# A change to a kernel

A Trainium2 kernel in raw Bass. Each change is traced through the code before it is run; then its result is given, and at the end why.

## The inputs

From the reference program:

~~~python
D_MODEL = 1024
BATCH = 1
SEQ = 512
DEPTH = 2
N_A_LAYERS = DEPTH // 2
N_B_LAYERS = DEPTH - N_A_LAYERS
SB_HEADS = 16
SB_HEAD_DIM = D_MODEL // SB_HEADS
DIFF_HEAD_DIM = 64
DIFF_HEADS = D_MODEL // (2 * DIFF_HEAD_DIM)
DIFF_V_DIM = 2 * DIFF_HEAD_DIM
ROPE_THETA = 10000.0
Q_BLOCK = 128
EPS = 1e-6
kernel_name = "yoco_stickbreak_diffattn_hybrid"
_drawn_inputs = setup_inputs
def setup_inputs(seed: int = 0) -> dict:
    key = jax.random.key(seed)
    ks = jax.random.split(key, 16)
    d = D_MODEL
    s_in = d ** -0.5
    x = jax.random.normal(ks[0], (BATCH, SEQ, d), jnp.float32)
    positions = jnp.broadcast_to(jnp.arange(SEQ, dtype=jnp.int32)[None, :], (BATCH, SEQ))
    a_norm_g = 1.0 + 0.02 * jax.random.normal(ks[1], (N_A_LAYERS, d), jnp.float32)
    a_w_in = jax.random.normal(ks[2], (N_A_LAYERS, d, 4 * d), jnp.float32) * s_in
    a_w_out = jax.random.normal(ks[3], (N_A_LAYERS, d, d), jnp.float32) * s_in
    kv_norm_g = 1.0 + 0.02 * jax.random.normal(ks[4], (d,), jnp.float32)
    w_kv = jax.random.normal(ks[5], (d, 2 * d), jnp.float32) * s_in
    k_norm_g = 1.0 + 0.02 * jax.random.normal(ks[6], (DIFF_HEAD_DIM,), jnp.float32)
    b_norm_g = 1.0 + 0.02 * jax.random.normal(ks[7], (N_B_LAYERS, d), jnp.float32)
    b_w_in = jax.random.normal(ks[8], (N_B_LAYERS, d, 2 * d), jnp.float32) * s_in
    b_q_norm_g = 1.0 + 0.02 * jax.random.normal(ks[9], (N_B_LAYERS, DIFF_HEAD_DIM), jnp.float32)
    b_lambda = 0.1 * jax.random.normal(ks[10], (N_B_LAYERS, 4, DIFF_HEAD_DIM), jnp.float32)
    b_subln_g = 1.0 + 0.02 * jax.random.normal(ks[11], (N_B_LAYERS, DIFF_V_DIM), jnp.float32)
    b_w_out = jax.random.normal(ks[12], (N_B_LAYERS, d, d), jnp.float32) * s_in
    return {"x": x, "positions": positions, "a_norm_g": a_norm_g, "a_w_in": a_w_in,
            "a_w_out": a_w_out, "kv_norm_g": kv_norm_g, "w_kv": w_kv, "k_norm_g": k_norm_g,
            "b_norm_g": b_norm_g, "b_w_in": b_w_in, "b_q_norm_g": b_q_norm_g,
            "b_lambda": b_lambda, "b_subln_g": b_subln_g, "b_w_out": b_w_out}
def setup_inputs(seed=0):
    import zlib
    import numpy as np
    out = dict(_drawn_inputs(seed))
    spreads = {}
    factors = {'a_norm_g': 3.975,
     'kv_norm_g': 5.715,
     'k_norm_g': 7.019,
     'b_norm_g': 5.723,
     'b_q_norm_g': 7.319,
     'b_subln_g': 23.052}
    for name, (base, spread) in spreads.items():
        noise = np.random.default_rng([zlib.crc32(name.encode()), seed]).standard_normal(out[name].shape)
        drawn = base * np.exp(spread * noise) if base else spread * noise
        out[name] = __import__('jax').numpy.asarray(drawn.astype(out[name].dtype))
    for name, factor in factors.items():
        out[name] = (out[name] * factor).astype(out[name].dtype)
    return out
~~~

## The kernel

This version passes the check below. Parts that the changes do not touch are left out, as marked.

~~~python
import math
from contextlib import ExitStack
import numpy as np
import concourse.bass as bass
from concourse import mybir
P = 128
SEQ = 512
D = 1024
TT = SEQ // P
KT = D // P
DH = 64
EPS = 1e-6
THETA = 10000.0
LAM_INIT = 0.8 - 0.6 * math.exp(-0.3 * 1)
MASKED = -1e30
NO_SIGN = 0x7FFFFFFF
SCALE = 1.0 / math.sqrt(DH)
HALF = 512
F32 = mybir.dt.float32
F32R = mybir.dt.float32r
I32 = mybir.dt.int32
ACT = mybir.ActivationFunctionType
ALU = mybir.AluOpType
AX = mybir.AxisListType
STRIP = {0: (0, 512), 1: (512, 384), 3: (896, 128), 2: (1024, 256)}
QSTRIP = {i: STRIP[TT - 1 - i] for i in range(TT)}
BANKS = [(0, 512), (512, 512), (1024, 256)]
BANK_STRIPS = [[0], [1, 3], [2]]
CAUSAL = 1280
BANK_B = {(c, b): 2 * b + c for c in (0, 1) for b in range(3)}
RING_A, RING_B = 6, 4
G_V = 0
G_QK0 = 14
G_BODY = 20
G_GLAST = G_BODY + 6 * 7
G_OUT = G_GLAST + 2
N_A = G_OUT + 16
H_KV = N_A
H_Q0 = H_KV + 28
H_Q1 = H_KV + 34
H_BODY = H_KV + 36
H_GATES = H_BODY + 4 * 6
H_OUT = H_GATES + 4
N_ALL = H_OUT + 16
assert N_A == 80 and N_ALL == 160
def slot_of(g):
    return (g + 2) % RING_A if g < N_A else (g - N_A) % RING_B
def v_slab(n):
    return G_V + n + (4 if G_V + n >= G_QK0 else 0)
def kv_slab(n):
    return H_KV + n + (2 if H_KV + n >= H_Q0 else 0)
BUSY_A, BUSY_B = 30, 14
SPLITS_B = [(0, 0), (1, 0), (0, 1), (2, 0), (1, 1), (3, 0), (2, 1), (3, 1),
            *((k, to) for k in range(4, KT) for to in (0, 1))]
ACT_HI = [*(v_slab(n) for n in range(RING_A, 16)), *range(G_OUT + RING_A, G_OUT + 16),
          *(kv_slab(n) for n in range(RING_B, 32)), *range(H_OUT + RING_B, H_OUT + 16)]
R_A, R_B, R_K, R_Q0 = 1, 2, 3, 5
R_HEAD = R_Q0 + 1
OUT_BANK_A = [7, 6, 1, 2, 3, 4, 5, 0]
EARLY = RING_A
V_BY_ACT = 6
OUT_BANK_B = [6, 1, 3, 5, 2, 4, 0, 7]
def ring(g):
    return RING_A if g < N_A else RING_B
def loads_of(g):
    s = slot_of(g)
    n = sum(1 for x in range(min(g + 1, N_A)) if slot_of(x) == s)
    return n + sum(1 for x in range(N_A, g + 1) if slot_of(x) == s)
class Steps:
    def __init__(self, eng, sem):
        self.eng, self.sem, self.n, self.off = eng, sem, 0, 0
    def done(self, ins):
        ins.then_inc(self.sem, 1)
        self.n += 1
        return self.n
    def wait(self, n=None):
        self.eng.wait_ge(self.sem, self.off + (self.n if n is None else n))
    def link(self, ins):
        self.done(ins)
        self.wait()
    def enter(self, i, first, per):
        self.off, self.n0, self.per = (i - first) * per, self.n, per
    def leave(self, rounds):
        assert self.n - self.n0 == self.per, (self.n - self.n0, self.per)
        self.n, self.off = self.n0 + rounds * self.per, 0
def build(nc, x, positions, a_norm_g, a_w_in, a_w_out, kv_norm_g, w_kv, k_norm_g, b_norm_g,
# ... lines 87 to 91 left out
    def sb(name, shape, dt=F32, where=ctx):
        return where.enter_context(nc.sbuf_tensor(name, shape, dt))
    def sem(name):
        return ctx.enter_context(nc.semaphore(name))
    def cols(c0, n):
        return slice(c0, c0 + n)
    xs = sb("xs", [P, TT, D])
    h1_hi = sb("h1_hi", [P, KT, SEQ], F32R)
    h1_lo = sb("h1_lo", [P, KT, SEQ], F32R)
# ... lines 101 to 161 left out
    bank = ctx.enter_context(nc.psum_tensor("bank", [P, 8, 512], F32))
    banks, bank = bank, [bank[:, i, :] for i in range(8)]
# ... lines 164 to 198 left out
    s_pv = sem("block_output_ready")
# ... lines 200 to 205 left out
    s_si = sem("gate_silu")
# ... lines 207 to 231 left out
    s_oq = sem("output_squared")
    s_ot = sem("output_times_gate")
# ... lines 234 to 254 left out
    def split_no(n, k, to):
        return k + 1 if n == 0 else KT + 1 + SPLITS_B.index((k, to))
    def in_pe_order(m):
        return 2 * (m % 3) + m // 3
    def mean_cols(first, last):
        return (8 if last else 0), (8 if first else 12)
    def bulk_tile(eng, end, m):
        if m % TT == TT - 1:
            eng.wait_ge(s_wu, end)
        else:
            eng.wait_ge(s_mm, 3 * (m // TT) + m % TT + 1)
# ... lines 266 to 268 left out
        def slab(g, src, i=0, per=0):
            s, prior = slot_of(g), g - ring(g)
            if prior >= 0:
                sp_.wait_ge(s_w, i * per + (prior + 1))
            dst = w_raw[s][:, :]
            if len(src.shape) == 3:
                dst = dst.rearrange("p (a b) -> p a b", a=src.shape[1])
            sp_.dma_start(dst, src).then_inc(s_wl[s], 16)
        def block_slabs(g, w, c0, i=0, per=0):
            for kh in (0, 1):
                slab(g + kh, w[:, 4 * kh:4 * kh + 4, bass.ds(c0, P)], i, per)
        def bulk_slabs(g, w, c0, which=range(2 * KT)):
            for n in which:
                slab(g + n, w[:, n % KT, cols(c0 + n // KT * HALF, HALF)])
# ... lines 283 to 297 left out
        def swap_halves(n):
            sp_.wait_ge(s_qu, n)
            for c in range(4):
                o = 32 * (c ^ 1)
                sp_.dma_start(qrot[32 * c:32 * c + 32, :], qs[o:o + 32, :]).then_inc(s_qr, 16)
# ... lines 303 to 351 left out
        def waited():
            pool.sem_inc(s_pw, 1)
# ... lines 354 to 371 left out
        def values_a(p):
            src = v32[:, :, bass.ds(p * P, P)].rearrange("p j (a b) -> p j a b", a=2)
            pool.wait_ge(s_pv, p)
            split_v(src, va_parts[0], va_parts[1])
        def split_v(src, dhi, dlo):
            waited()
            st.link(nc.gpsimd.tensor_copy(dhi, src))
            waited()
            nc.gpsimd.tensor_tensor(dlo, src, dhi.bitcast(F32), ALU.subtract).then_inc(s_v, 1)
# ... lines 381 to 401 left out
        def key(h):
            pool.wait_ge(s_z, h * 6 + 48)
            split_v(k32[:, bass.ds(h, 1), :].rearrange("p a n -> p (a n)"), k_hi[:, :], k_lo[:, :])
        def value(h):
            pool.wait_ge(s_pv, h + KT)
            split_v(v32[:, :, bass.ds(h * P, P)], vb_hi[:, :, :], vb_lo[:, :, :])
# ... lines 408 to 446 left out
    def _(pe):
        def three(o, ahi, alo, bhi, blo, start=False, stop=False):
            pe.matmul(o, ahi, bhi, start=start, stop=False, skip_group_check=True)
            pe.matmul(o, ahi, blo, start=False, stop=False, skip_group_check=True)
            return pe.matmul(o, alo, bhi, start=False, stop=stop, skip_group_check=True)
        def slab_tiles(s):
            return [w[s][:, :].rearrange("p (a b) -> p a b", a=4) for w in (w_hi, w_lo)]
        def project(g, src_hi, src_lo, o, i=0, per=0, between=None):
            for kh in (0, 1):
                pe.wait_ge(s_w, i * per + (g + kh + 1))
                whi, wlo = slab_tiles(slot_of(g + kh))
                for kk in range(4):
                    k = 4 * kh + kk
                    mm = three(o, whi[:, kk, :], wlo[:, kk, :], src_hi[:, k, :], src_lo[:, k, :],
                               start=(k == 0), stop=(k == KT - 1))
                mm.then_inc(s_wu, 1)
                if kh == 0 and between:
                    between()
        def bulk_step(g, n0, k, src_hi, src_lo, freed=None, first=0, banks_of=range(8), tiles=range(TT)):
            pe.wait_ge(s_w, g + 1)
            whi, wlo = w_hi[slot_of(g)][:, :], w_lo[slot_of(g)][:, :]
            for t in tiles:
                if freed and k == 0 and n0 + t >= 6:
                    pe.wait_ge(freed, first + n0 + t - 5)
                mm = three(bank[(n0 + t) % 6 if freed else banks_of[n0 + t]][:, :], src_hi[:, k, cols(t * P, P)], src_lo[:, k, cols(t * P, P)],
                           whi, wlo, start=(k == 0), stop=(k == KT - 1))
                if t == TT - 1:
                    mm.then_inc(s_wu, 1)
                elif k == KT - 1:
                    mm.then_inc(s_mm, 1)
# ... lines 477 to 489 left out
        def keep_busy(m, n):
            for _ in range(n):
                pe.matmul(bank[2][:, 0:m.shape[-1]], ident_r[:, :], m, start=True, stop=True, skip_group_check=True)
# ... lines 493 to 508 left out
        def mask(o, c0, n, gap, m):
            if n == 1:
                pe.matmul(o[:, cols(c0, P)], ident_r[:, :], m[:, :], start=True, stop=False, skip_group_check=True)
            else:
                pe.matmul(o.rearrange("p (a b) -> p a b", b=P)[:, c0 // P:c0 // P + gap // P + 1:gap // P, :],
                          ident_r[:, :], m[:, :].unsqueeze(1).to_broadcast([P, 2, P]), start=True, stop=False,
                          skip_group_check=True)
        def scores_a(p, first=False):
            pe.wait_ge(s_qk, p * 2 + 2)
            if not first:
# ... lines 519 to 532 left out
        def suffix_sums(p, h):
            pe.wait_ge(s_sl, p * 6 + (3 * h + 3))
            for b in range(3):
                for j in BANK_STRIPS[b]:
                    for i in range(j, TT):
                        n = STRIP[i][1]
                        c = STRIP[j][0] - BANKS[b][0] + (i - j) * P
                        for part in (hi, lo):
                            mm = pe.matmul(bank[3 * h + b][:, cols(c, n)], (neg_tri if i == j else neg_one)[:, :],
                                           part[h][:, cols(STRIP[i][0], n)], start=False, stop=False,
                                           skip_group_check=True)
                mm.then_inc(s_t, 1)
        def attend_a(p, h, o=bank[7]):
            if h == 0:
                pe.wait_ge(s_v, p + 1)
            pe.wait_ge(s_al, p * 6 + (3 * h + 3))
            for j in range(TT):
                v = slice(DH * h, DH * h + P)
                seg = cols(*STRIP[j])
                mm = three(o[:, j * P:SEQ], va_hi[:, j, v], va_lo[:, j, v], hi[h][:, seg], lo[h][:, seg],
                           start=(h == 0 and j == 0), stop=(h == 1 and j == TT - 1))
            if h == 1:
                mm.then_inc(s_pv, 1)
        def pair(p, first=False, last=False):
            scores_a(p, first)
            if not first:
                attend_a(p - 1, 1)
            project(G_GLAST if last else G_BODY, h1_hi, h1_lo, bank[6][:, :], p, 0 if last else 6)
            if last:
                suffix_sums(p, 0)
# ... lines 563 to 569 left out
                return
            if not first:
                pe.wait_ge(s_og, p)
            project(G_BODY + 2, h1_hi, h1_lo, bank[7][:, :], p, 6, between=lambda: suffix_sums(p, 0))
            suffix_sums(p, 1)
            pe.wait_ge(s_gc, p + 1)
            pe.wait_ge(s_ga, p + 1)
            project(G_BODY + 4, h1_hi, h1_lo, bank[6][:, :], p, 6)
            pe.wait_ge(s_qk, p * 2 + 3)
            attend_a(p, 0)
        def early_tile(t):
            pe.wait_ge(s_o, EARLY)
            for k in range(EARLY):
                pe.wait_ge(s_w, G_OUT + k + 1)
                whi, wlo = w_hi[slot_of(G_OUT + k)][:, :], w_lo[slot_of(G_OUT + k)][:, :]
                three(bank[OUT_BANK_A[t]][:, :], h2_hi[:, k, cols(t * P, P)], h2_lo[:, k, cols(t * P, P)], whi, wlo,
                      start=(k == 0))
        pe.wait_ge(s_vk, V_BY_ACT)
        pe.wait_ge(s_vkd, 2)
        pair(0, first=True)
        with pe.Fori(1, KT - 1) as i:
            pair(i)
        pair(KT - 1, last=True)
        for k in range(EARLY):
            bulk_step(G_OUT + k, 0, k, h2_hi, h2_lo, banks_of=OUT_BANK_A, tiles=(2, 3))
# ... lines 595 to 598 left out
        pe.wait_ge(s_ah, 6 * KT)
        def project_out(g, n0, between):
            for half in (0, 1):
                for k in range(KT):
                    if half == 0:
                        pe.wait_ge(s_o, n0 + k + 1)
                    bulk_step(g + half * KT + k, half * TT, k, h2_hi, h2_lo)
                    if (half, k) in between:
                        between[half, k]()
        for k in range(KT):
            bulk_step(G_OUT + KT + k, TT, k, h2_hi, h2_lo, banks_of=OUT_BANK_A)
        pe.wait_ge(s_x2, TT)
        keep_busy(h2_hi[:, 0, :], BUSY_B)
        turn_input(0, 4, 1, 0)
        def turn_keys(n):
            pe.wait_ge(s_kr, n + 1)
            if n >= 2:
                pe.wait_ge(s_kc, n - 1)
            for hd in range(4):
                tr = pe.transpose(bank[6 + n % 2][:, cols(hd * P, P)], kc[:, n % 2, cols(hd * P, P)], ident[:, :])
            tr.then_inc(s_kt, 1)
        def sums(q=None, o=None):
            if q is not None:
                pe.wait_ge(s_qq, q + 1)
            if o is not None:
                pe.wait_ge(s_ot, o + 1)
            for i in range(TT):
                if q is not None:
                    mm = pe.matmul(bank[7][:, 2 * i:2 * i + 2], qsq[:, cols(i * P, P)], sel,
                                   start=(i == 0), stop=(i == TT - 1), skip_group_check=True)
                if o is not None:
                    mm = pe.matmul(bank[7][:, 8 + i:9 + i], osq[:, cols(i * P, P)], ones_c,
                                   start=(q is None and i == 0), stop=(i == TT - 1), skip_group_check=True)
            mm.then_inc(s_sum, 1)
        turn_after = {12: 0, 13: 1, 15: 2, 16: 3, 20: 4, 21: 5, 22: 6, 24: 7}
        for grp in range(4):
            for k in range(KT):
                if grp == 0:
                    pe.wait_ge(s_h, split_no(1, k, 0))
                elif k == 0:
                    pe.wait_ge(s_h, 3 * KT)
                if kv_slab(grp * KT + k) == H_Q0 + 2:
                    pe.wait_ge(s_kc, KT)
                    project(H_Q0, h1_hi, h1_lo, bank[6][:, :])
                bulk_step(kv_slab(grp * KT + k), 4 * grp, k, h2_hi, h2_lo, s_vk, V_BY_ACT)
                if kv_slab(grp * KT + k) == H_Q0 + 2:
                    sums(q=0)
                if grp == 0 and k < 4:
                    turn_input(k + 4, k + 5, 1, split_no(1, k, 1))
                if grp * KT + k in turn_after:
                    turn_keys(turn_after[grp * KT + k])
        def scores_b(h, first):
            pe.wait_ge(s_qk, h + (2 * KT + 1))
            pe.wait_ge(s_v, KT + 1 if first else h * 2 + KT)
            for c in (1, 0):
                for b in range(3):
                    if c == 0 and not first:
                        pe.wait_ge(s_al, h * 3 + (46 + b))
                    mask(bank[BANK_B[c, b]][:, :], (3 * P, 2 * P, P)[b], len(BANK_STRIPS[b]), P, mask_b)
            for b in range(3):
                for j in BANK_STRIPS[b]:
                    i = TT - 1 - j
                    at, n = STRIP[j][0] - BANKS[b][0], STRIP[j][1]
                    for step, (q, k) in enumerate(((q_hi, k_hi), (q_hi, k_lo), (q_lo, k_hi))):
                        for c in (0, 1):
                            rows = slice(DH * c, DH * c + DH)
                            mm = pe.matmul(bank[BANK_B[c, b]][:, cols(at, n)], q[rows, cols(i * P, P)],
                                           k[rows, 0:n], start=False, stop=False, skip_group_check=True)
                            if j == BANK_STRIPS[b][-1] and step == 2:
                                mm.then_inc(s_z, 1)
        def o_roots(h):
            pe.wait_ge(s_rb, h + 3)
            for i in range(TT):
                tr = pe.transpose(bank[7][:, cols(i * P, P)], means[:, 20 + i:21 + i].to_broadcast([P, P]),
                                  ident[:, :])
            tr.then_inc(s_or, 1)
        def turn_probs(h):
            pe.wait_ge(s_cm, h + 1)
            for b in range(3):
                for j in BANK_STRIPS[b]:
                    for i in range(j, TT):
                        c = STRIP[j][0] - BANKS[b][0] + (i - j) * P
                        tr = pe.transpose(bank[BANK_B[0, b]][:, cols(c, P)],
                                          pr[0][:, cols(QSTRIP[i][0] + j * P, P)], ident[:, :])
                tr.then_inc(s_tr, 1)
        def attend_b(h, values, o=bank[7]):
            pe.wait_ge(s_v, values)
            for j in range(TT):
                if j < 3:
                    pe.wait_ge(s_al, h * 3 + (48 + [1, 2, 3][j]))
                seg = cols(*STRIP[j])
                mm = three(o[:, j * P:SEQ], vb_hi[:, j, :], vb_lo[:, j, :], at_hi[:, seg], at_lo[:, seg],
                           start=(j == 0), stop=(j == TT - 1))
            mm.then_inc(s_pv, 1)
        def attend_before(h, n_before):
            if n_before == 2:
                pe.wait_ge(s_og, h + (KT - 1))
            else:
                pe.wait_ge(s_rq, R_HEAD)
            attend_b(h - 1, h * 2 + (KT + 1))
        def head(h, n_before):
            scores_b(h, n_before == 0)
            def roots():
                if n_before == 2:
                    o_roots(h - 2)
                elif not n_before:
                    pe.wait_ge(s_rq, R_Q0)
            def sum_and_turn():
                sums(h + 1, h - 1 if n_before else None)
                turn_probs(h)
            if n_before:
                pe.wait_ge(s_gc, h + KT)
                pe.wait_ge(s_ga, h + KT)
            else:
                pe.wait_ge(s_qcp, 2)
            project(H_BODY, h1_hi, h1_lo, bank[6][:, :], h, 4, between=roots)
            if n_before:
                attend_before(h, n_before)
            pe.wait_ge(s_qcp, h + 3)
            project(H_BODY + 2, h1_hi, h1_lo, bank[6][:, :], h, 4, between=sum_and_turn)
        def early_tile(t):
            for k in range(RING_B):
                pe.wait_ge(s_o, KT + k + 1)
                bulk_step(H_OUT + k, 0, k, h2_hi, h2_lo, banks_of=OUT_BANK_B, tiles=(t,))
        pe.wait_ge(s_qcp, 1)
        project(H_Q1, h1_hi, h1_lo, bank[6][:, :])
        pe.wait_ge(s_vk, V_BY_ACT + 16)
        head(0, 0)
        head(1, 1)
        with pe.Fori(2, KT - 2) as i:
            head(i, 2)
        h = KT - 2
        scores_b(h, False)
        pe.wait_ge(s_gc, h + KT)
        pe.wait_ge(s_ga, h + KT)
        project(H_GATES, h1_hi, h1_lo, bank[6][:, :], between=lambda: o_roots(h - 2))
        attend_before(h, 2)
        sums(h + 1, h - 1)
        pe.wait_ge(s_gc, h + KT + 1)
        pe.wait_ge(s_ga, h + KT + 1)
        project(H_GATES + 2, h1_hi, h1_lo, bank[6][:, :], between=lambda: turn_probs(h))
        scores_b(KT - 1, False)
        pe.wait_ge(s_gc, 2 * KT)
        pe.wait_ge(s_ga, 2 * KT)
        early_tile(0)
        o_roots(KT - 3)
        attend_before(KT - 1, 2)
        pe.wait_ge(s_pe, 8 * KT - 6)
        early_tile(1)
        sums(o=KT - 2)
        turn_probs(KT - 1)
        early_tile(2)
        attend_b(KT - 1, 3 * KT, bank[0])
        o_roots(KT - 2)
        early_tile(3)
        bulk_step(H_OUT + 4, 0, 4, h2_hi, h2_lo, banks_of=OUT_BANK_B)
        pe.wait_ge(s_og, 2 * KT - 1)
        sums(o=KT - 1)
        pe.wait_ge(s_o, 2 * KT - 2)
        bulk_step(H_OUT + 5, 0, 5, h2_hi, h2_lo, banks_of=OUT_BANK_B)
        o_roots(KT - 1)
        for k in (KT - 2, KT - 1):
# ... lines 761 to 765 left out
    def _(act):
        A = nc.scalar.activation
        def squares(n, t, half):
            if n == 0:
                act.wait_ge(s_x[t], 16)
            else:
                act.wait_ge(s_x2, half * TT + t + 1)
            A(v32[:, t, cols(half * HALF, HALF)], xs[:, t, cols(half * HALF, HALF)], ACT.Square,
              accum_out=ssx[:, half * TT + t:half * TT + t + 1]).then_inc(s_sq, 1)
        def norm_last_rows(n):
            act.wait_ge(s_rx, n + 1)
            for half in (0, 1):
                seg = cols(half * HALF, HALF)
                A(v32[:, TT - 1, seg], xs[:, TT - 1, seg], ACT.Copy, scale=rx[:, TT - 1:TT]).then_inc(s_xa, 1)
        def slab_hi(g):
            s = slot_of(g)
            act.wait_ge(s_wl[s], 16 * loads_of(g))
            act.wait_ge(s_wu, g - ring(g) + 1)
            A(w_hi[s][:, :], w_raw[s][:, :], ACT.Copy).then_inc(s_whia, 1)
        def root(src, dst, n, i=0, per=0):
            act.wait_ge(s_rq, i * per + n)
            A(dst, src, ACT.Ln).then_inc(s_rl, 1)
            act.wait_ge(s_rl, i * per + n)
            A(dst, dst, ACT.Exp, scale=-0.5).then_inc(s_ry, 1)
        def split_input(n, k, to):
            act.wait_ge(s_tp, n * KT + k + 1)
            if to:
                act.wait_ge(s_h, split_no(1, k, 0))
            g, dst = (0, h1_hi) if n == 0 else ((1, h2_hi), (2, h1_hi))[to]
            A(dst[:, k, :], bank[4 + k % 4][:, :], ACT.Copy, scale=gain[:, g, k:k + 1]).then_inc(s_hh, 1)
        nc.scalar.preload_act_table_set("natural_log_exp_and_others")
# ... lines 797 to 817 left out
        for k in range(KT):
# ... lines 819 to 821 left out
            if k >= 4:
                slab_hi(v_slab(RING_A + k - 4))
        def q_hi_a(used):
            act.wait_ge(s_wu, used)
            A(q_hi[:, :], bank[7][:, :], ACT.Copy, scale=SCALE).then_inc(s_qkh, 1)
        def k_hi_a(used):
            act.wait_ge(s_wu, used)
            A(k_hi[:, :], bank[6][:, :], ACT.Copy).then_inc(s_qkh, 1)
        def values_a(n):
            bulk_tile(act, v_slab((n // TT + 1) * KT - 1) + 1, n)
            A(v32[:, n % TT, cols(n // TT * HALF, HALF)], bank[n % 6][:, :], ACT.Copy).then_inc(s_vk, 1)
# ... lines 833 to 849 left out
        for n in (TT, TT + 2):
            values_a(n)
        def gate_copy(used):
            act.wait_ge(s_wu, used)
            A(g32[:, :], bank[6][:, :], ACT.Copy).then_inc(s_gc, 1)
        def gate_log(n):
            act.wait_ge(s_ga, n)
            A(ge[:, :], ge[:, :], ACT.Exp, scale=-1.0).then_inc(s_gx, 1)
            act.wait_ge(s_gx, n)
            A(ge[:, :], ge[:, :], ACT.Ln, bias=1.0).then_inc(s_gl, 1)
        def gate_exp(n):
            act.wait_ge(s_gs, n)
            A(ge[:, :], ge[:, :], ACT.Exp).then_inc(s_gg, 1)
        def gate_abs_a(n):
            A(ge[:, :], bank[6][:, :], ACT.Abs).then_inc(s_ga, 1)
        def pair(p, first=False, last=False):
            def ab(m):
                act.wait_ge(s_z, p * 6 + (in_pe_order(m) + 1))
                if not first:
                    act.wait_ge(s_al, p * 6 + (3 * (m // 3) - 3))
                A(ex[m // 3][:, cols(*BANKS[m % 3])], bank[m][:, 0:BANKS[m % 3][1]], ACT.Abs).then_inc(s_ab, 1)
            def e(m):
                seg = cols(*BANKS[m % 3])
                act.wait_ge(s_ab, p * 6 + (m + 1))
                A(ex[m // 3][:, seg], ex[m // 3][:, seg], ACT.Exp, scale=-1.0).then_inc(s_e1, 1)
            def l(m):
                seg = cols(*BANKS[m % 3])
                act.wait_ge(s_e1, p * 6 + (m + 1))
                A(ex[m // 3][:, seg], ex[m // 3][:, seg], ACT.Ln, bias=1.0).then_inc(s_ln, 1)
            def weights(h):
                for b in range(3):
                    act.wait_ge(s_t, p * 6 + (3 * h + b + 1))
                    A(ex[h][:, cols(*BANKS[b])], bank[3 * h + b][:, 0:BANKS[b][1]], ACT.Exp)
                for b in range(3):
                    A(hi[h][:, cols(*BANKS[b])], bank[3 * h + b][:, 0:BANKS[b][1]], ACT.Exp).then_inc(s_ah, 1)
# ... lines 885 to 912 left out
        pair(0, first=True)
        with act.Fori(1, KT - 1) as i:
            pair(i)
        pair(KT - 1, last=True)
        for g in range(G_OUT + RING_A, G_OUT + 14):
            slab_hi(g)
# ... lines 919 to 926 left out
        def bulk_copy(n):
            bulk_tile(act, kv_slab((n // TT + 1) * KT - 1) + 1, 4 * TT + n)
            dst = kraw if n < 8 else v32
            A(dst[:, n % TT, cols((n % 8) // TT * HALF, HALF)], bank[n % 6][:, :], ACT.Copy).then_inc(s_vk, 1)
        def keys_turned(n):
            act.wait_ge(s_kt, n + 1)
            A(k32[:, cols(4 * (n // TT), 4), cols(n % TT * P, P)],
              bank[6 + n % 2][:, :].rearrange("p (a b) -> p a b", a=4), ACT.Copy).then_inc(s_kc, 1)
        def key_square(n):
            if n >= 2:
                act.wait_ge(s_kred, n - 1)
            act.wait_ge(s_vk, V_BY_ACT + n + 1)
            A(ksq[:, n % 2, :], kraw[:, n % TT, cols(n // TT * HALF, HALF)], ACT.Square).then_inc(s_ksq, 1)
        def q_copy(n, used):
            act.wait_ge(s_wu, used)
            act.wait_ge(s_qct, n - 1)
            act.wait_ge(s_qq, n - 1)
            A(q32[:, :], bank[6][:, :], ACT.Copy).then_inc(s_qcp, 1)
        def q_square(n):
            act.wait_ge(s_qcp, n)
            act.wait_ge(s_sum, n - 1)
            A(qsq[:, :], q32[:, :], ACT.Square).then_inc(s_qq, 1)
        def q_round(h):
            act.wait_ge(s_q32, h + 1)
            A(q_hi[:, :], qc[:, :], ACT.Copy).then_inc(s_qkh, 1)
        def kv_hi(*ns):
            for n in ns:
                slab_hi(kv_slab(n))
        for k, to in SPLITS_B:
            split_input(1, k, to)
            if k >= 4 and to:
                kv_hi(k)
        kv_hi(8, 9, 10)
# ... lines 960 to 981 left out
        root(tiny[:, 0:32], tiny[:, 32:64], R_K + 1)
        kv_hi(21, 22, 23, 24)
        keys_turned(4)
        kv_hi(25)
        keys_turned(5)
        kv_hi(26)
        keys_turned(6)
        for n in range(8, 12):
            bulk_copy(n)
        kv_hi(27)
        keys_turned(7)
        kv_hi(28, 29)
        act.wait_ge(s_wu, H_Q0 + 2)
        A(q32[:, :], bank[6][:, :], ACT.Copy).then_inc(s_qcp, 1)
        act.wait_ge(s_qcp, 1)
        A(qsq[:, :], q32[:, :], ACT.Square).then_inc(s_qq, 1)
        kv_hi(30, 31)
        q_round(0)
        root(means[:, 0:8], means[:, 12:20], R_Q0)
        for n in range(12, 16):
            bulk_copy(n)
        def gate_parts(h, used):
            act.wait_ge(s_si, h + KT)
            gate_copy(used)
            gate_abs_a(h + (KT + 1))
            gate_log(h + (KT + 1))
        def head(h, first=False, gate=None, q_used=None, q_next=True, later=None):
            if gate is not None:
                gate_parts(h - 1, gate)
            elif later is not None and h == KT - 1:
                gate_parts(h, later)
            for b, strips in enumerate(((3,), (2, 0), (1,))):
                act.wait_ge(s_nb, h * 3 + (b + 1))
                for i in strips:
                    for c in (0, 1):
                        at, w = QSTRIP[i]
                        A(pr[c][:, cols(at, w)], bank[BANK_B[c, b]][:, cols(at - BANKS[b][0], w)], ACT.Exp,
                          bias=tiny[:, 8 + 2 * i + c:9 + 2 * i + c], scale=means[:, 12 + 2 * i + c:13 + 2 * i + c],
                          accum_out=tiny[:, 16 + 2 * i + c:17 + 2 * i + c]).then_inc(s_pe, 1)
                if b == 0 and q_next:
                    q_square(h + 2)
                if b == 1 and gate is not None:
                    gate_exp(h + KT)
            if q_used is not None:
                q_copy(h + 3, q_used)
            if later is not None and h == KT - 2:
                gate_parts(h, later)
            if q_next:
                act.wait_ge(s_z, h * 6 + 54)
                q_round(h + 1)
            if not first:
                output_square(h - 1)
            if later is not None and h == KT - 1:
                gate_exp(h + KT + 1)
            c0, c1 = mean_cols(first, not q_next)
            root(means[:, c0:c1], means[:, 12 + c0:12 + c1], R_HEAD, h, 1)
            for b in range(3):
                act.wait_ge(s_tr, h * 3 + (b + 1))
                A(at_hi[:, cols(*BANKS[b])], bank[BANK_B[0, b]][:, 0:BANKS[b][1]], ACT.Copy).then_inc(s_ah, 1)
            if later is not None and h == KT - 2:
                gate_exp(h + KT + 1)
        def output_square(h, o=bank[7]):
            act.wait_ge(s_pv, h + (KT + 1))
            A(osq[:, :], o[:, :], ACT.Square).then_inc(s_oq, 1)
        q_copy(2, H_Q1 + 2)
        head(0, first=True, q_used=H_BODY + 2)
        with act.Fori(1, KT - 2) as i:
            head(i, gate=i * 4 + H_BODY, q_used=i * 4 + (H_BODY + 2))
        head(KT - 2, gate=H_GATES, later=H_GATES + 2)
        head(KT - 1, q_next=False, later=H_GATES + 4)
        output_square(KT - 1, bank[0])
        slab_hi(H_OUT + 4)
        slab_hi(H_OUT + 5)
# ... lines 1055 to 1058 left out
    def _(dve):
        st = Steps(dve, s_ds)
        V = nc.vector
        TS, TTN, STT = V.tensor_scalar, V.tensor_tensor, V.scalar_tensor_tensor
        def newton(ms, y, tmp, dst, n):
            dve.wait_ge(s_ry, n)
            st.link(TTN(tmp, y, y, ALU.mult))
            st.link(STT(out=tmp, in0=ms, scalar=-0.5, op0=ALU.mult, in1=tmp, op1=ALU.mult))
            return STT(out=dst, in0=tmp, scalar=1.5, op0=ALU.add, in1=y, op1=ALU.mult)
# ... lines 1068 to 1073 left out
        def norm_rows(n):
            dve.wait_ge(s_sq, 8 * n + 8)
            st.link(TTN(tiny[:, 0:4], ssx[:, 0:4], ssx[:, 4:8], ALU.add))
            TS(tiny[:, 0:4], tiny[:, 0:4], 1.0 / D, EPS, ALU.mult, ALU.add).then_inc(s_rq, 1)
            newton(tiny[:, 0:4], tiny[:, 4:8], tiny[:, 8:12], rx, R_A + n).then_inc(s_rx, 1)
            dve.wait_ge(s_rx, n + 1)
            for half in (0, 1):
                seg = cols(half * HALF, HALF)
                for t in range(TT - 1):
                    TS(v32[:, t, seg], xs[:, t, seg], rx[:, t:t + 1], None, ALU.mult).then_inc(s_xn, 1)
        def split_input(n, k, to):
            dve.wait_ge(s_hh, split_no(n, k, to))
            g, dhi, dlo = (0, h1_hi, h1_lo) if n == 0 else ((1, h2_hi, h2_lo), (2, h1_hi, h1_lo))[to]
            STT(out=dlo[:, k, :], in0=bank[4 + k % 4][:, :], scalar=gain[:, g, k:k + 1], op0=ALU.mult,
                in1=dhi[:, k, :].bitcast(F32), op1=ALU.subtract).then_inc(s_h, 1)
# ... lines 1089 to 1091 left out
        def q_lo_a(n):
            dve.wait_ge(s_qkh, n)
            STT(out=q_lo[:, :], in0=bank[7][:, :], scalar=SCALE, op0=ALU.mult, in1=q_hi[:, :].bitcast(F32),
                op1=ALU.subtract).then_inc(s_qk, 1)
        def k_lo_a(n):
            dve.wait_ge(s_qkh, n)
            TTN(k_lo[:, :], bank[6][:, :], k_hi[:, :].bitcast(F32), ALU.subtract).then_inc(s_qk, 1)
        def gate_abs(n):
            dve.wait_ge(s_gc, n)
            TS(ge[:, :].bitcast(I32), g32[:, :].bitcast(I32), NO_SIGN, None, ALU.bitwise_and).then_inc(s_ga, 1)
        def gate_log(n):
            dve.wait_ge(s_gl, n)
            STT(out=ge[:, :], in0=g32[:, :], scalar=0.0, op0=ALU.min, in1=ge[:, :],
                op1=ALU.subtract).then_inc(s_gs, 1)
        def gate_silu(n):
            dve.wait_ge(s_gg, n)
            TTN(silu[:, :], g32[:, :], ge[:, :], ALU.mult).then_inc(s_si, 1)
        def kept(p):
            return (v[:, bass.ds(p, 1), :].rearrange("p a n -> p (a n)") for v in (h2_hi, h2_lo))
        def keep_hi(p, n):
            dve.wait_ge(s_og, n)
            dhi, dlo = kept(p)
            V.tensor_copy(dhi, og[:, :]).then_inc(s_oh, 1)
        def keep_lo(p, n):
            dve.wait_ge(s_oh, n)
            dhi, dlo = kept(p)
            TTN(dlo, og[:, :], dhi.bitcast(F32), ALU.subtract).then_inc(s_o, 1)
        def keep_output(p, n):
            keep_hi(p, n)
            keep_lo(p, n)
        def gated_a(p, o=bank[7]):
            dve.wait_ge(s_pv, p + 1)
            dve.wait_ge(s_si, p + 1)
            TTN(og[:, :], o[:, :], silu[:, :], ALU.mult).then_inc(s_og, 1)
        def pair(p, first=False, last=False):
            def soft(m):
                seg = cols(*BANKS[m % 3])
                dve.wait_ge(s_ln, p * 6 + (m + 1))
                STT(out=sp[m // 3][:, seg], in0=bank[m][:, 0:BANKS[m % 3][1]], scalar=0.0, op0=ALU.max,
                    in1=ex[m // 3][:, seg], op1=ALU.add).then_inc(s_sp, 1)
            def soft_hi(m):
                seg = cols(*BANKS[m % 3])
                dve.wait_ge(s_sp, p * 6 + (m + 1))
                V.tensor_copy(hi[m // 3][:, seg], sp[m // 3][:, seg]).then_inc(s_sh, 1)
            def soft_lo(m):
                seg, h = cols(*BANKS[m % 3]), m // 3
                dve.wait_ge(s_sh, p * 6 + (m + 1))
                TTN(lo[h][:, seg], sp[h][:, seg], hi[h][:, seg].bitcast(F32), ALU.subtract).then_inc(s_sl, 1)
            def weights_lo(h):
                for b in range(3):
                    seg = cols(*BANKS[b])
                    dve.wait_ge(s_ah, p * 6 + (3 * h + b + 1))
                    TTN(lo[h][:, seg], ex[h][:, seg], hi[h][:, seg].bitcast(F32), ALU.subtract).then_inc(s_al, 1)
# ... lines 1145 to 1201 left out
        V.tensor_reduce(lam_s[:, 0:2], lam_p2, AX.X, ALU.add).then_inc(s_sin, 1)
        TS(gsub, gsub, 1.0 - LAM_INIT, None, ALU.mult)
        for c in range(4):
            last = TS(gq_s[32 * c:32 * c + 32, :], gq_c[32 * c:32 * c + 32, :], 1.0 - 2.0 * (c % 2), None, ALU.mult)
        st.link(last)
        dve.wait_ge(s_cs, 3)
        sin, cos = sines[:, 0:640], sines[:, 640:1280]
        TS(cg_q[:, :], cos[:, 0:SEQ], gq_c, None, ALU.mult)
        TS(sg_q[:, :], sin[:, 0:SEQ], gq_s, None, ALU.mult)
        sin_n, cos_n = (v[:, SEQ:640].rearrange("p (t d) -> p t d", t=TT) for v in (sin, cos))
        for a in (0, 1):
            def gk(b):
                return gk_r[:, 32 * b:32 * b + 32].unsqueeze(1).to_broadcast([P, TT, 32])
# ... lines 1215 to 1221 left out
        for n in (TT + 1, 2 * TT - 1):
            bulk_tile(dve, v_slab(2 * KT - 1) + 1, n)
            V.tensor_copy(v32[:, n % TT, cols(HALF, HALF)], bank[n % 6][:, :]).then_inc(s_vkd, 1)
        pair(0, first=True)
        with dve.Fori(1, KT - 1) as i:
            pair(i)
        pair(KT - 1, last=True)
        gated_a(KT - 1, bank[0])
        keep_output(KT - 1, KT)
        def add_residual(g, m, half, banks_of=range(8)):
            for n in range(half * TT, half * TT + TT):
                t, seg = n % TT, cols(n // TT * HALF, HALF)
                bulk_tile(dve, g + (n // TT + 1) * KT, m + n)
                TTN(xs[:, t, seg], bank[banks_of[n]][:, :], xs[:, t, seg], ALU.add).then_inc(s_x2, 1)
# ... lines 1236 to 1240 left out
        def comps(v):
            return v.rearrange("p (a d) -> p a d", d=DH)
# ... lines 1243 to 1263 left out
        def q_rotate(n):
            dve.wait_ge(s_qcp, n)
            TTN(qs[:, :], q32[:, :], sg_q[:, :], ALU.mult).then_inc(s_qu, 1)
            TTN(qc[:, :], q32[:, :], cg_q[:, :], ALU.mult).then_inc(s_qct, 1)
        def q_add(n):
            dve.wait_ge(s_qct, n)
            dve.wait_ge(s_qr, n * 64)
            TTN(qc[:, :], qc[:, :], qrot[:, :], ALU.add).then_inc(s_q32, 1)
        def q_low(n):
            dve.wait_ge(s_qkh, n + 16)
            TTN(q_lo[:, :], qc[:, :], q_hi[:, :].bitcast(F32), ALU.subtract).then_inc(s_qk, 1)
        def mean_squares(c0, c1):
            if c0 == 0:
                ins = TS(means[:, 0:8], bank[7][:, 0:8], DH * EPS, None, ALU.add)
            if c1 == 12:
                ins = STT(out=means[:, 8:12], in0=bank[7][:, 8:12], scalar=1.0 / P, op0=ALU.mult, in1=eps_sums,
                          op1=ALU.add)
            ins.then_inc(s_rq, 1)
        def root_newton(c0, c1, n):
            return newton(means[:, c0:c1], means[:, 12 + c0:12 + c1], tiny[:, 32:32 + c1 - c0],
                          means[:, 12 + c0:12 + c1], n)
        def o_scale(h):
            dve.wait_ge(s_or, h + 1)
            TTN(og[:, :], ot[:, :], bank[7][:, :], ALU.mult).then_inc(s_og, 1)
        def o_times_gate(h, o=bank[7]):
            dve.wait_ge(s_pv, h + (KT + 1))
            dve.wait_ge(s_oq, h + 1)
            dve.wait_ge(s_si, h + (KT + 1))
            STT(out=ot[:, :], in0=o[:, :], scalar=gsub, op0=ALU.mult, in1=silu[:, :],
                op1=ALU.mult).then_inc(s_ot, 1)
        def head(h, n_before, q_next=True, q_after=True, gate=True):
            def biases(v, b):
                strips = v.rearrange("p (i c) -> p i c", c=2)
                return strips[:, (slice(3, 4), slice(0, 3, 2), slice(1, 2))[b], :]
            for b in range(3):
                dve.wait_ge(s_z, h * 6 + (48 + 2 * b + 2))
                for j in BANK_STRIPS[b]:
                    i, (at, w) = TT - 1 - j, STRIP[j]
                    ins = V.tensor_reduce(tiny[:, 2 * i:2 * i + 2],
                                          banks[:, 2 * b:2 * b + 2, cols(at - BANKS[b][0], w)], AX.X, ALU.max)
                st.link(ins)
                if b == 0:
                    dve.wait_ge(s_rb, h + 1)
                STT(out=biases(tiny[:, 8:16], b), in0=biases(tiny[:, 0:8], b), scalar=-1.0, op0=ALU.mult,
                    in1=biases(means[:, 12:20], b), op1=ALU.mult).then_inc(s_nb, 1)
            if n_before == 2:
                o_scale(h - 2)
            if gate:
                gate_log(h + KT)
            def combine(rows, i0, exps):
                part, ratio = tiny[:, 24 + i0:26 + i0], tiny[:, 28 + i0:30 + i0]
                dve.wait_ge(s_pe, h * 8 + exps)
                st.link(V.reciprocal(part, tiny[:, 17 + 2 * i0:21 + 2 * i0:2]))
                st.link(STT(out=ratio, in0=part, scalar=neg_lam, op0=ALU.mult, in1=tiny[:, 16 + 2 * i0:20 + 2 * i0:2],
                            op1=ALU.mult))
                for i in rows:
                    seg = cols(*QSTRIP[i])
                    ins = STT(out=pr[0][:, seg], in0=pr[1][:, seg], scalar=tiny[:, 28 + i:29 + i], op0=ALU.mult,
                              in1=pr[0][:, seg], op1=ALU.add)
                return ins
            combine((3, 2), 2, 4)
            if q_next:
                q_add(h + 2)
            if gate:
                gate_silu(h + KT)
            combine((0, 1), 0, 8).then_inc(s_cm, 1)
            if n_before:
                o_times_gate(h - 1)
            if q_next:
                q_low(h + 2)
            if n_before == 2:
                keep_hi(h - 2, h + (KT - 1))
                keep_lo(h - 2, h + (KT - 1))
            if not gate and n_before:
                gate_log(2 * KT)
                gate_silu(2 * KT)
            c0, c1 = mean_cols(not n_before, not q_next)
            dve.wait_ge(s_sum, h + 2)
            mean_squares(c0, c1)
            root_newton(c0, c1, h + R_HEAD).then_inc(s_rb, 1)
            st.link(STT(out=eps_sums, in0=tiny[:, 16:24:2], scalar=EPS, op0=ALU.mult, in1=tiny[:, 16:24:2],
                        op1=ALU.mult))
            for b in range(3):
                dve.wait_ge(s_ah, h * 3 + (48 + b + 1))
                TTN(at_lo[:, cols(*BANKS[b])], bank[BANK_B[0, b]][:, 0:BANKS[b][1]],
                    at_hi[:, cols(*BANKS[b])].bitcast(F32), ALU.subtract).then_inc(s_al, 1)
            if q_after:
                q_rotate(h + 3)
        q_rotate(1)
        dve.wait_ge(s_sum, 1)
        mean_squares(0, 8)
        q_add(1)
        q_low(1)
        root_newton(0, 8, R_Q0).then_inc(s_rb, 1)
        q_rotate(2)
        head(0, 0, gate=False)
        head(1, 1)
        with dve.Fori(2, KT - 2) as i:
            st.enter(i, 2, 10)
            head(i, 2)
            st.leave(KT - 4)
        head(KT - 2, 2, q_after=False)
        gate_log(2 * KT - 1)
        gate_silu(2 * KT - 1)
        head(KT - 1, 2, q_next=False, q_after=False, gate=False)
        o_scale(KT - 2)
        keep_hi(KT - 2, 2 * KT - 1)
        o_times_gate(KT - 1, bank[0])
        keep_lo(KT - 2, 2 * KT - 1)
        dve.wait_ge(s_sum, KT + 2)
        mean_squares(8, 12)
        root_newton(8, 12, R_HEAD + KT).then_inc(s_rb, 1)
        o_scale(KT - 1)
        keep_output(KT - 1, 2 * KT)
        add_residual(H_OUT, 8 * TT, 0, OUT_BANK_B)
        add_residual(H_OUT, 8 * TT, 1, OUT_BANK_B)
_INS = ["x", "positions", "a_norm_g", "a_w_in", "a_w_out", "kv_norm_g", "w_kv", "k_norm_g", "b_norm_g",
        "b_w_in", "b_q_norm_g", "b_lambda", "b_subln_g", "b_w_out"]
def kernel(**inputs):
    import concourse.bacc as bacc
    from concourse.bass_utils import run_bass_kernel_spmd as run
    nc = bacc.Bacc("TRN2", target_bir_lowering=False, num_devices=1)
    arrays = {n: np.ascontiguousarray(inputs[n]) for n in _INS}
    arrays["rope_freq"] = (np.float32(THETA) ** (-np.arange(0, DH, 2, dtype=np.float32) / np.float32(DH)))
    args = [nc.dram_tensor(f"in_{n}", a.shape, mybir.dt.from_np(a.dtype), kind="ExternalInput").ap()
            for n, a in arrays.items()]
    args.append(nc.dram_tensor("out_x", (1, SEQ, D), F32, kind="ExternalOutput").ap())
    build(nc, *args)
    r = run(nc, [{f"in_{n}": a for n, a in arrays.items()}], core_ids=[0])
    return r.results[0]["out_x"]
~~~

## The check

Each version is built for the chip and then run in the instruction-level simulator with its race detector on. The run must end, and the outputs must be finite and agree with the reference within bounds. A version can fail by a data race, a semaphore race, a deadlock, NaN or inf, wrong values, a read of memory that it has not written, or a refusal by the build. The simulator fills memory that was never written with NaN and refuses most reads of bytes that still belong to an earlier tile.

## Change 1, to the kernel above

~~~diff
--- before.py
+++ after.py
@@ -622,6 +622,7 @@
                 pe.wait_ge(s_qq, q + 1)
             if o is not None:
                 pe.wait_ge(s_ot, o + 1)
+                pe.wait_ge(s_oq, o + 1)
             for i in range(TT):
                 if q is not None:
                     mm = pe.matmul(bank[7][:, 2 * i:2 * i + 2], qsq[:, cols(i * P, P)], sel,
@@ -733,10 +734,12 @@
         pe.wait_ge(s_ga, h + KT)
         project(H_GATES, h1_hi, h1_lo, bank[6][:, :], between=lambda: o_roots(h - 2))
         attend_before(h, 2)
-        sums(h + 1, h - 1)
+        def sum_and_turn_last():
+            sums(h + 1, h - 1)
+            turn_probs(h)
         pe.wait_ge(s_gc, h + KT + 1)
         pe.wait_ge(s_ga, h + KT + 1)
-        project(H_GATES + 2, h1_hi, h1_lo, bank[6][:, :], between=lambda: turn_probs(h))
+        project(H_GATES + 2, h1_hi, h1_lo, bank[6][:, :], between=sum_and_turn_last)
         scores_b(KT - 1, False)
         pe.wait_ge(s_gc, 2 * KT)
         pe.wait_ge(s_ga, 2 * KT)
@@ -1000,10 +1003,12 @@
         root(means[:, 0:8], means[:, 12:20], R_Q0)
         for n in range(12, 16):
             bulk_copy(n)
-        def gate_parts(h, used):
+        def gate_copies(h, used):
             act.wait_ge(s_si, h + KT)
             gate_copy(used)
             gate_abs_a(h + (KT + 1))
+        def gate_parts(h, used):
+            gate_copies(h, used)
             gate_log(h + (KT + 1))
         def head(h, first=False, gate=None, q_used=None, q_next=True, later=None):
             if gate is not None:
@@ -1022,14 +1027,19 @@
                     q_square(h + 2)
                 if b == 1 and gate is not None:
                     gate_exp(h + KT)
-            if q_used is not None:
+                if b == 1 and first:
+                    q_copy(h + 3, q_used)
+            if q_used is not None and not first:
                 q_copy(h + 3, q_used)
             if later is not None and h == KT - 2:
-                gate_parts(h, later)
+                gate_copies(h, later)
+                output_square(h - 1)
             if q_next:
                 act.wait_ge(s_z, h * 6 + 54)
                 q_round(h + 1)
-            if not first:
+            if later is not None and h == KT - 2:
+                gate_log(h + (KT + 1))
+            elif not first:
                 output_square(h - 1)
             if later is not None and h == KT - 1:
                 gate_exp(h + KT + 1)
@@ -1287,11 +1297,10 @@
             TTN(og[:, :], ot[:, :], bank[7][:, :], ALU.mult).then_inc(s_og, 1)
         def o_times_gate(h, o=bank[7]):
             dve.wait_ge(s_pv, h + (KT + 1))
-            dve.wait_ge(s_oq, h + 1)
             dve.wait_ge(s_si, h + (KT + 1))
             STT(out=ot[:, :], in0=o[:, :], scalar=gsub, op0=ALU.mult, in1=silu[:, :],
                 op1=ALU.mult).then_inc(s_ot, 1)
-        def head(h, n_before, q_next=True, q_after=True, gate=True):
+        def head(h, n_before, q_next=True, q_after=True, gate=True, silu_first=False):
             def biases(v, b):
                 strips = v.rearrange("p (i c) -> p i c", c=2)
                 return strips[:, (slice(3, 4), slice(0, 3, 2), slice(1, 2))[b], :]
@@ -1322,9 +1331,11 @@
                               in1=pr[0][:, seg], op1=ALU.add)
                 return ins
             combine((3, 2), 2, 4)
+            if silu_first:
+                gate_silu(h + KT)
             if q_next:
                 q_add(h + 2)
-            if gate:
+            if gate and not silu_first:
                 gate_silu(h + KT)
             combine((0, 1), 0, 8).then_inc(s_cm, 1)
             if n_before:
@@ -1362,7 +1373,7 @@
             st.enter(i, 2, 10)
             head(i, 2)
             st.leave(KT - 4)
-        head(KT - 2, 2, q_after=False)
+        head(KT - 2, 2, q_after=False, silu_first=True)
         gate_log(2 * KT - 1)
         gate_silu(2 * KT - 1)
         head(KT - 1, 2, q_next=False, q_after=False, gate=False)
~~~

### Trace

1. The diff, hunk by hunk:
- `sums` on PE: adds `pe.wait_ge(s_oq, o + 1)` beside the `s_ot` wait.
- PE tail, h=6: `sums(7, 5)` moves from before the waits for the last gate into the middle of `project(H_GATES + 2)`, ahead of `turn_probs(6)`. Banks 7 and 6.
- ACT: `gate_parts` is split into `gate_copies` plus `gate_log`.
- ACT head: for head 0, `q_copy(3, ...)` moves to after the exps of b=1. For h=6 the order becomes `gate_copies`, `output_square(5)`, `q_round(7)`, `gate_log(15)`.
- DVE `o_times_gate`: loses `dve.wait_ge(s_oq, h + 1)`.
- DVE head: `silu_first` puts `gate_silu` before `q_add`; used at h=6.

2. New PE wait. `output_square(h)` is the only printed incrementer of `s_oq`, one per head. `sums(h+1, h-1)` waits for s_oq >= h. At h=1 that is 1, from `output_square(0)` in ACT head 1. At h=4 it is 4, from `output_square(3)`. `sums(o=7)` waits for 8, from `output_square(KT-1, bank[0])`. The counts match. The reads of `osq` by the ones_c matmuls are therefore ordered after its write, and the writes of `bank[7]` by `sums` come after both readers of the attend output (`s_ot` and `s_oq`).

3. Can the new wait hang at h=1? ACT reaches `output_square(0)` after `q_copy(4, H_BODY+6)`, which needs the first projection of head 1, and after `q_round(2)`, which needs s_z 60. PE finishes `scores_b(1)`, `project(H_BODY)` and `attend_before` before the second projection whose middle holds `sums`. PE also waits for s_qcp 4 there, given by that same `q_copy`. Formerly `s_ot` depended on `s_oq` in any case, so the demand on PE is not new. No cycle.

4. PE tail, h=6. The order is now: `project(H_GATES)`, `attend_before(6,2)`, waits for s_gc 15 and s_ga 15, first half of `H_GATES + 2`, `sums(7,5)`, `turn_probs(6)`, second half. ACT in head 6: `gate_copies(6, H_GATES+2)` waits for s_si 14 and the first projection, then gives s_gc 15 and s_ga 15. `output_square(5)` waits for s_pv 14, which `attend_before` has issued without needing ACT's later work. `sums` needs s_qq 8 (`q_square(8)` after b=0), s_ot 6 and s_oq 6. DVE `o_times_gate(5)` needs s_pv 14 and s_si 14. All are supplied.

5. Does the s_si wait in `gate_copies` close? `gate_silu(14)` waits for s_gg 14, from `gate_exp(14)` after b=1 in ACT head 6. That waits for s_gs 14, from DVE `gate_log(14)` before `combine`. `silu_first` only moves it earlier, past `q_add(8)`, whose inputs do not touch g32 or ge. The overwrite of g32 and ge by `gate_copies` waits for s_si 14, so the old values have been read. `gate_log(15)` on ACT waits for s_ga 15 itself, and its later `gate_exp(15)` waits for s_gs 15, given by DVE after head 6. Before it, ACT has already issued the three `at_hi` copies DVE needs. Closed.

6. Head 0 on ACT: `q_copy(3, H_BODY+2)` after b=1. Its waits are s_wu H_BODY+2 (PE's first projection of head 0, whose `roots` needs s_rq 5, already sent by DVE), s_qct 2 from `q_rotate(2)` before head 0, and s_qq 2 from `q_square(2)` issued after b=0. The exps of b=2 do not feed that projection in the printed lines. No hang. q32's earlier readers are covered by s_qct and s_qq.

7. `sums` inside `project`: bank 7 against bank 6, so the start flags clear different banks. Means in `bank[7][:, 0:12]` are read by DVE after s_sum 8, and the next write of bank 7 is `o_roots(KT - 3)`, which waits for s_rb 8, sent by `root_newton` of head 6 after that read. This one is sound.

8. The removed wait. What did `dve.wait_ge(s_oq, h + 1)` order? `o_times_gate(h)` on DVE reads `in0=o[:, :]`, all 512 columns of bank 7 on 128 partitions. `output_square(h)` on ACT does `A(osq[:, :], o[:, :], ACT.Square)`, the same bank and partitions. Both are released by `s_pv >= h + (KT + 1)`. The question is whether some other wait separates them.
Middle trip, head 3, o=2: ACT issues exps of head 3, `q_copy(6)`, `q_round(4)`, then the square after s_pv 11. DVE issues `combine((0, 1), 0, 8)` after s_pe 32, then `o_times_gate(2)` after s_pv 11 and s_si 11. s_pe 32 comes from ACT's exps before the square. s_si 11 is DVE's own, behind s_gg 11, sent by ACT after b=1, also before the square. Nothing after the square reaches DVE until s_sum, and that wait stands after `o_times_gate`. In the other direction, ACT's waits before the square include none sent after `o_times_gate(2)`. The two reads are unordered.

9. First and last trips. Head 1, o=0: same, with s_si 9 from DVE's own `gate_silu(9)`. Head 6: `output_square(5)` now comes right after `gate_copies`, still tied to nothing on DVE later than s_si 14. Final: `output_square(7, bank[0])` and `o_times_gate(7, bank[0])` both wait on s_pv 16, with no s_oq between; again unordered.

10. Is a read against a read a fault? The Trainium skill's PSUM page states that two different engines on one bank and quadrant at once raise PSUM_COLLISION, ScalarE read with VectorE read included, and that readers mostly get wrong data; the hardware neither arbitrates nor stalls. The kernel itself guards this elsewhere: `split_input` on ACT has `if to: act.wait_ge(s_h, split_no(1, k, 0))`, where the ACT read of the bank into h1_hi has no data dependence on DVE's write of h2_lo, only the shared bank `4 + k % 4`. Likewise `at_lo` and `q_lo_a` read a bank only after ACT's read has signalled. So the removed wait was what kept ACT and DVE apart on bank 7.

11. Weighing. Deadlock, semaphore counts, new WAR hazards on g32, ge, osq and bank 7 all close. The remaining fault is the unordered ACT and DVE reads of bank 7, met first at head 1 and repeated through to bank 0 at the end. It is a PSUM bank conflict that nothing orders, and should be reported before any value is compared. The residual doubt is whether the detector counts two reads of one bank. The forecast is a data race.

Verdict before the run: it fails with a data race (chance of passing: 17 in 100).

### Result

The version failed with a data race.

~~~text
PsumBankConflict: PSUM bank conflict (core 0): DVE READ(bank) and the earlier Activation READ(bank) both use PSUM bank 7, partitions 0-31, and nothing orders them: the earlier instruction is Activation instruction #490 and engine DVE is only synchronized with Activation instructions through #487.
Prior Instruction I-4464 : ACT Activation wait:S[block_output_ready]>=R[Activation_tmp_4416] out=[dt.float32@osq_set:[[512, 128], [1, 512]]] in=[dt.float32@bank_set+3584:[[4096, 128], [1, 512]], 0, 1, 0] func=ActivationFunctionType.Square  update:S[output_squared]++1
Current Instruction I-5198 : DVE TensorScalarPtr wait:S[gate_silu]>=9 out=[dt.float32@ot_set:[[512, 128], [1, 512]]] in=[dt.float32@bank_set+3584:[[4096, 128], [1, 512]], dt.float32@small_set+16:[[160, 128], [1, 1]], dt.float32@silu_set:[[512, 128], [1, 512]]] op0=AluOpType.mult reverse0=False op1=AluOpType.mult reverse1=False apply_transpose=False is_tensor_scalar_addr=False is_scalar_tensor_tensor=True is_tensor_tensor_scan=False negate_second_output=False  update:S[output_times_gate]++1
~~~

## Trying a fix

Steps 8 and 9 found this. Activation #490 is `output_square(0)`; the DVE read waiting for `gate_silu` >= 9 is `o_times_gate(0)` in head 1. Both start at offset 3584 = 7*512, bank 7. DVE's knowledge stops at #487, so its deleted `s_oq` wait must return.

~~~diff
--- before.py
+++ after.py
@@ -1298,4 +1298,5 @@
         def o_times_gate(h, o=bank[7]):
             dve.wait_ge(s_pv, h + (KT + 1))
+            dve.wait_ge(s_oq, h + 1)
             dve.wait_ge(s_si, h + (KT + 1))
             STT(out=ot[:, :], in0=o[:, :], scalar=gsub, op0=ALU.mult, in1=silu[:, :],
~~~

`output_square(h)` gives `s_oq` h + 1, so every DVE read of the output follows the square, including bank 0 at h=7. In head 6 `output_square(5)` needs `s_si` 14, which `gate_silu(14)` gives before `o_times_gate(5)`; no cycle arises. The `st` counts are unchanged. The other moves keep their waits. The main risk is a second fault after head 1, where the first run stopped. Chance of passing: 91 in 100.

The patched version passed the check.

The pass confirms the restored DVE wait in the simulator; the patched version was not run on a chip. It cures the fault for each head and bank 0, giving up only the overlap of square and multiply. "must return" is too strong: `output_square` waiting for `s_ot` would separate the pair too. No other printed place needs mending. The change's PE wait on `s_oq` is redundant again and harmless.

## Why change 1 failed

The deciding rule is in the message and in the Trainium skill's PSUM page: two engines may not use one bank and quadrant at once, read against read included. Before the change, the square's own increment held back the DVE multiply. The wait moved to PE cannot do that, because it holds back PE from its `sums` on, and the DVE multiply waits for nothing that comes after it: that `sums` itself needs the multiply's `s_ot`. That page reports a hardware error and mostly wrong data for colliding readers on trn2, so a run on a chip would be expected to go wrong whenever the reads overlap.

The trace in hindsight. Step 8 decided it, by showing for head 3 that `s_pe` 32 and `s_gg` 11 both precede the square. Step 9 carried this to head 1, and step 10 supplied the read-against-read rule. One phrase of step 1 is wrong: the waits before `project(H_GATES + 2)` are for gate 15, as step 4 says, and the last gate is 16. No conclusion rests on it. Step 9 also leaves out the pair of head 7, `output_square(6)` and `o_times_gate(6)` on bank 7, which is just as unordered.

The result settles the doubt left in step 11, "whether the detector counts two reads of one bank": it does. The same unordered pair in heads 2 to 7 and on bank 0 at the end was not run past the first report, and the restored wait covers them all. The patched version keeps the `s_oq` wait in `sums`, the moved `sums`, the early `q_copy`, the split gate work and `silu_first`, which fits the closures of steps 2 to 7 in the simulator.

To carry over. When a wait is moved from one PSUM reader to a later consumer, check whether it also kept two engines' reads of one bank apart. Trace which increments of the other engine still reach the reader that lost it, even where no data passes between the two.
